# A change to a kernel

A Trainium2 kernel in raw Bass. Each change is traced through the code before it is run; then its result is given, and at the end why.

## The inputs

From the reference program:

~~~python
D_MODEL = 1024
BATCH = 1
SEQ = 256
DEPTH = 2
BLOCK_Q = 128
N_BRANCHES = 4
BRANCH_WIDTH = 256
A_HEADS = 4
A_DIM = 64
IDX_HEADS = 4
IDX_DIM = 64
TOPK_MAX = 256
MLA_HEADS = 4
MLA_Q_RANK = 256
MLA_KV_RANK = 128
MLA_NOPE = 64
MLA_ROPE = 32
MLA_V = 64
ROPE_THETA = 10000.0
SB_HEADS = 4
SB_DIM = 64
DIFF_HEADS = 4
DIFF_QK = 32
DIFF_V = 2 * DIFF_QK
N_ALIBI_HEADS = A_HEADS + DIFF_HEADS
D_FF = 2816
N_EXPERTS = 8
TOP_K = 2
D_FF_EXPERT = 3584
EPS = 1e-6
IN_SIZES = (
    A_HEADS * A_DIM, A_DIM, A_DIM,
    IDX_HEADS * IDX_DIM, IDX_DIM, IDX_HEADS,
    MLA_Q_RANK, MLA_KV_RANK, MLA_ROPE,
    SB_HEADS * SB_DIM, SB_HEADS * SB_DIM, SB_HEADS * SB_DIM,
    DIFF_HEADS * 2 * DIFF_QK, DIFF_HEADS * 2 * DIFF_QK, DIFF_HEADS * DIFF_V,
    N_BRANCHES * D_MODEL,
)
IN_COLS = sum(IN_SIZES)
kernel_name = 'hybrid_dsa_mla_stickbreak_diff_moe_block'
f32 = jnp.float32
_drawn_inputs = setup_inputs
def setup_inputs(seed: int = 0) -> dict:
    key = jax.random.key(seed)
    ks = iter(jax.random.split(key, 32))
    def nrm(shape, scale):
        return jax.random.normal(next(ks), shape, f32) * scale
    def gain(shape):
        return 1.0 + nrm(shape, 0.02)
    L, D = DEPTH, D_MODEL
    nd, nm = (DEPTH + 1) // 2, DEPTH // 2
    return {
        'x': nrm((BATCH, SEQ, D), 1.0),
        'c': nrm((BATCH, D), 1.0),
        'positions': jax.random.randint(next(ks), (BATCH, 1), 0, SEQ, dtype=jnp.int32) + jnp.arange(SEQ, dtype=jnp.int32)[None, :],
        'ada_w': nrm((L, D, 6 * D), 0.5 * D ** -0.5),
        'ada_b': nrm((L, 6 * D), 0.02),
        'norm1_g': gain((L, D)),
        'norm2_g': gain((L, D)),
        'w_in': nrm((L, D, IN_COLS), D ** -0.5),
        'mla_q_norm_g': gain((L, MLA_Q_RANK)),
        'mla_kv_norm_g': gain((L, MLA_KV_RANK)),
        'mla_w_uq': nrm((L, MLA_Q_RANK, MLA_HEADS * (MLA_NOPE + MLA_ROPE)), MLA_Q_RANK ** -0.5),
        'mla_w_ukv': nrm((L, MLA_KV_RANK, MLA_HEADS * (MLA_NOPE + MLA_V)), MLA_KV_RANK ** -0.5),
        'diff_lq1': nrm((L, DIFF_QK), 0.1),
        'diff_lk1': nrm((L, DIFF_QK), 0.1),
        'diff_lq2': nrm((L, DIFF_QK), 0.1),
        'diff_lk2': nrm((L, DIFF_QK), 0.1),
        'diff_norm_g': gain((L, DIFF_V)),
        'w_branch': nrm((L, N_BRANCHES, BRANCH_WIDTH, D), BRANCH_WIDTH ** -0.5),
        'w_out': nrm((L, D, D), D ** -0.5),
        'ffn_w1': nrm((nd, D, D_FF), D ** -0.5),
        'ffn_w3': nrm((nd, D, D_FF), D ** -0.5),
        'ffn_w2': nrm((nd, D_FF, D), D_FF ** -0.5),
        'router_w': nrm((nm, D, N_EXPERTS), D ** -0.5),
        'router_b': nrm((nm, N_EXPERTS), 0.01),
        'moe_w1': nrm((nm, N_EXPERTS, D, D_FF_EXPERT), D ** -0.5),
        'moe_w3': nrm((nm, N_EXPERTS, D, D_FF_EXPERT), D ** -0.5),
        'moe_w2': nrm((nm, N_EXPERTS, D_FF_EXPERT, D), D_FF_EXPERT ** -0.5),
        'final_norm_g': gain((D,)),
    }
def setup_inputs(seed=0):
    import zlib
    import numpy as np
    out = dict(_drawn_inputs(seed))
    spreads = {}
    factors = {'norm2_g': 3.413,
     'mla_q_norm_g': 8.0,
     'mla_kv_norm_g': 6.727,
     'diff_lq1': 3.845,
     'diff_lk1': 2.756,
     'diff_lq2': 7.334,
     'diff_lk2': 3.299,
     'diff_norm_g': 4.951,
     'router_b': 11.997,
     'final_norm_g': 9.801}
    for name, (base, spread) in spreads.items():
        noise = np.random.default_rng([zlib.crc32(name.encode()), seed]).standard_normal(out[name].shape)
        drawn = base * np.exp(spread * noise) if base else spread * noise
        out[name] = __import__('jax').numpy.asarray(drawn.astype(out[name].dtype))
    for name, factor in factors.items():
        out[name] = (out[name] * factor).astype(out[name].dtype)
    return out
~~~

## The kernel

This version passes the check below. Parts that the changes do not touch are left out, as marked.

~~~python
import math
from contextlib import ExitStack
import concourse.bass as bass
from concourse import mybir
from concourse.alu_op_type import AluOpType as ALU
P = 128
D = 1024
KB = D // P
SEQ = 256
TB = SEQ // P
L = 2
COLS = 256
HEADS = 4
EXPERTS = 8
TOPK = 64
D_FF = 2816
FFE = 3584
FG = D_FF // COLS
# ... lines 19 to 33 left out
ROW = {"ada_b": 0, "norm1": 48, "norm2": 56, "qn": 64, "kvn": 66, "c": 67, "final": 75, "diff": 83,
       "lq1": 84, "lk1": 85, "lq2": 86, "lk2": 87, "one_minus_lam": 88, "lam_init": 89}
NROW = 90
ATT = [("C", h) for h in range(4)] + [("B", i) for i in range(3)] + [("D", i) for i in range(6)] \
    + [("A", i) for i in range(3)]
NATT = len(ATT)
NSM = NATT - 4
BRANCH_ORDER = ("C", "B", "D", "A")
BRANCH_N = {"A": 0, "B": 1, "C": 2, "D": 3}
def head_cols(unit):
    b, i = unit
    if b == "D":
        return (0, 128, range(4 * i, 4 * i + 4)) if i < 2 else (128, 256, range(2 * (i - 2), 2 * (i - 2) + 2))
# ... lines 47 to 65 stand in the diff
ADA_ORDER = list(range(8, 24)) + list(range(8))
# ... lines 67 to 72 left out
MIX_CHUNKS = [c for u in UNITS for c in chunks_of(u)]
FFN_CHUNKS = ["w1_0", "w3_0"]
for _i in range(1, FG):
    FFN_CHUNKS += [f"w1_{_i}", f"w3_{_i}", f"w2_{_i - 1}"]
FFN_CHUNKS.append(f"w2_{FG - 1}")
CHUNKS = MIX_CHUNKS + FFN_CHUNKS
NMIX = len(MIX_CHUNKS)
SPLITS = CHUNKS
RAW = 3
HALVES = 4
# ... lines 83 to 91 left out
def trunk(nc, a, out):
# ... lines 93 to 97 left out
    with ctx:
        def sem(name):
            return ctx.enter_context(nc.semaphore(name))
# ... lines 101 to 103 left out
        C = {n: const[:, lo:hi] for n, (lo, hi) in CONST.items()}
        xT = sb("xT", [P, KB, SEQ])
        htmp = sb("htmp", [P, KB, SEQ])
        hh = sb("hh", [P, KB, SEQ], f32r)
        hl = sb("hl", [P, KB, SEQ], f32r)
# ... lines 109 to 111 left out
        adav = sb("adav", [P, 48])
        cond = sb("cond", [P, KB])
        hscale = sb("hscale", [P, KB])
        rstd = sb("rstd", [P, SEQ])
# ... lines 116 to 118 left out
        def mx(name, shape, dt=f32):
            return sb(name, shape, dt, mix)
        shi = mx("shi", [P, HALVES, 1024], f32r)
        slo = mx("slo", [P, HALVES, 1024], f32r)
        gates = mx("gates", [P, 32, SEQ])
# ... lines 124 to 126 left out
        aqT = mx("aqT", [P, 2, SEQ])
        akT = mx("akT", [P, SEQ])
# ... lines 129 to 136 stand in the diff
        dvt = mx("dvt", [P, TB, 256])
        mqT = mx("mqT", [96, HEADS, SEQ])
        mkT = mx("mkT", [96, HEADS, SEQ])
        mvt = mx("mvt", [P, TB, 256])
# ... lines 141 to 147 stand in the diff
        prob = mx("prob", [P, 2, 512])
        diag = mx("diag", [P, 2, 512])
        pT = mx("pT", [P, 2, 512])
        score = mx("score", [P, 384])
        work = mx("work", [P, 384])
# ... lines 153 to 159 stand in the diff
        SCB, TPB, YB = 2, 4, 6
# ... lines 161 to 175 left out
        split_used = [sem(f"split_used{i}") for i in range(HALVES)]
        acc_full = sem("acc_full")
# ... lines 178 to 180 left out
        squares = sem("squares")
# ... lines 182 to 184 left out
        h_ready = sem("h_ready")
        h_high = sem("h_high")
        h_split = sem("h_split")
        q_roped = sem("q_roped")
        k_roped = sem("k_roped")
        lat_squares = sem("lat_squares")
# ... lines 191 to 207 left out
        gates_ready = sem("gates_ready")
        part_used = sem("part_used")
# ... lines 210 to 215 stand in the diff
        x_fed = sem("x_fed")
# ... lines 217 to 231 left out
        def half_place(c, half):
            h = 2 * SPLITS.index(c) + half
            return h % HALVES, h // HALVES, n_of(2 * len(SPLITS), HALVES, h % HALVES)
        def width(c):
            return {"ik": 132, "ak": 192, "ckv": 192}.get(c, COLS)
        def wait_unit(eng, unit, l):
            c = last_of_unit(unit)
            if c is None:
                eng.wait_ge(acc_full, l * len(SIGNALLED) + SIGNALLED.index(unit) + 1)
            else:
                u, before, total = half_place(c, 1)
                eng.wait_ge(split_used[u], l * total + before + 1)
        def bank_of(unit):
            i = UNITS.index(unit)
            return i % 2, i // 2, n_of(len(UNITS), 2, i % 2)
        def wait_acc_free(eng, unit, l):
            b, before, total = bank_of(unit)
            eng.wait_ge(acc_free[b], l * total + before)
            return ps[b]
        def wait_drained(eng, unit, l):
            b, before, total = bank_of(unit)
            eng.wait_ge(acc_free[b], l * total + before + 1)
# ... lines 254 to 268 left out
        def read_out(ins, unit):
            ins.then_inc(acc_free[bank_of(unit)[0]], 1)
        def split_high(act, c, l):
            slot, arrived, total = raw_place(c)
            n = 4 * width(c)
            for half in range(2):
                u, before, used = half_place(c, half)
                if half == 0:
                    act.wait_ge(raw_full[slot], l * total + arrived)
                act.wait_ge(split_used[u], l * used + before)
                act.copy(shi[:, u, 0:n], raw[:, slot, half * n:(half + 1) * n]).then_inc(hi_done, 1)
        def split_low(dve, c, l):
            slot, _, _ = raw_place(c)
            n = 4 * width(c)
            for half in range(2):
                u, _, _ = half_place(c, half)
                h = 2 * SPLITS.index(c) + half
                dve.wait_ge(hi_done, l * 2 * len(SPLITS) + h + 1)
                dve.tensor_tensor(slo[:, u, 0:n], raw[:, slot, half * n:(half + 1) * n],
                                  shi[:, u, 0:n].bitcast(f32), ALU.subtract).then_inc(split_full[u], 1)
# ... lines 289 to 385 left out
        EUNITS = [(0, 0), (0, 1)]
# ... lines 387 to 489 left out
        def _(pe):
# ... lines 491 to 507 left out
            with pe.Fori(0, L) as l:
                def chunk_product(unit, c, parts):
                    acc = wait_acc_free(pe, unit, l)
                    w = width(c)
                    first = True
# ... lines 513 to 521 stand in the diff
                                    ins = three(acc[:, o0:o1], whi, wlo, hh[:, k, :], hl[:, k, :],
                                                first, k == KB - 1)
# ... lines 524 to 528 left out
                        ins.then_inc(split_used[u], 1)
# ... lines 530 to 539 left out
                def ada(acc, sums):
                    for n, chunk in enumerate(sums):
                        for j in range(2):
# ... lines 543 to 562 stand in the diff
                        pe.wait_ge(first_summed, 8)
                        carry(pe)
                        pe.wait_ge(ada_summed, l * ADA_HALVES)
                        ada(acc, [ada_first[:, n, :] for n in range(8)])
# ... lines 567 to 573 stand in the diff
                        mm(acc[:, 0:2], C["ones"][0:32, :], small[0:32, 0:2], start=True, stop=True).then_inc(acc_full, 1)
                    elif name == "mla_stats":
                        acc = wait_acc_free(pe, name, l)
# ... lines 577 to 583 stand in the diff
                            pe.wait_ge(small_w_loaded, 32 * (l + 1))
# ... lines 585 to 590 left out
                        ins.then_inc(acc_full, 1)
# ... lines 592 to 624 left out
                    elif name[:2] == "wb":
# ... lines 626 to 630 left out
                        for k in range(2):
# ... lines 632 to 639 left out
                            if q == 3:
                                ins.then_inc(split_used[u], 1)
# ... lines 642 to 651 stand in the diff
                    ins.then_inc(pe_order, 1)
                    pe.wait_ge(pe_order, rows_no[0])
                rows_no = [0]
                def index_scores(i):
                    b, before, total = sc_place(f"I{i}")
                    pe.wait_ge(sc_free[b], l * total + before)
                    if i == 0:
                        wait_drained(pe, "iq", l)
# ... lines 660 to 762 left out
                for t in range(NATT + 2):
# ... lines 764 to 769 left out
                    if t >= 2:
# ... lines 771 to 778 stand in the diff
                                c = f"w{1 + 2 * n}_{g}"
# ... lines 780 to 782 left out
                                for half in range(2):
                                    u, before, _ = half_place(c, half)
                                    pe.wait_ge(split_full[u], before + 1)
# ... lines 786 to 791 stand in the diff
                                                        k == 0 and j == 0, k == KB - 1)
                                    ins.then_inc(split_used[u], 1)
                        if g >= 1:
                            pe.wait_ge(glu_split, g)
                            for j in range(2):
                                u, before, _ = half_place(f"w2_{g - 1}", j)
                                pe.wait_ge(split_full[u], before + 1)
                                for m in range(KB):
                                    ins = three(ps[4 + m // 2][:, (m % 2) * 256:(m % 2) * 256 + 256],
                                                shi[:, u, m * 128:(m + 1) * 128], slo[:, u, m * 128:(m + 1) * 128],
# ... lines 802 to 810 stand in the diff
# ... lines 811 to 831 left out
            with pe.Fori(0, npass) as p:
# ... lines 833 to 852 left out
                with pe.Fori(0, EXPERTS) as e:
# ... lines 854 to 905 left out
                    for q in range(4):
                        if q >= 2:
                            pe.wait_ge(x_added, it * 4 + q - 1)
                        for j in range(2):
                            m = 2 * q + j
                            ins = mm(ps[6 + q % 2][:, j * 256:(j + 1) * 256], ysb[:, m * 128:(m + 1) * 128],
# ... lines 912 to 919 stand in the diff
# ... lines 920 to 927 left out
        def _(act):
            A = act.activation
            step_no = [0]
            def step(ins):
                step_no[0] += 1
                ins.then_inc(act_order, 1)
                act.wait_ge(act_order, step_no[0])
            for b in (0, 2):
                act.wait_ge(x_turned, b + 1)
                act.copy(xT[:, 2 * b:2 * b + 2, :].rearrange("p k s -> p (k s)"), ps[b][:]).then_inc(x_kept, 1)
            act.wait_ge(rope_arg, 1)
            A(sinT[64:96, :], sinT[64:96, :], ACT.Sin).then_inc(rope_ready, 1)
            A(cosT[64:96, :], cosT[64:96, :], ACT.Sin, bias=C["half_pi"][64:96, :], scale=-1.0).then_inc(rope_ready, 1)
            act.wait_ge(x_kept, 4)
            with act.Fori(0, L) as l:
                split_to = [0]
                def advance(c):
                    want = min(SPLITS.index(c) + 2, NMIX)
# ... lines 946 to 962 stand in the diff
# ... lines 963 to 969 left out
                    elif name == "cq":
                        step(act.copy(cqT[:].rearrange("p k s -> p (k s)"), acc[:]))
# ... lines 972 to 978 stand in the diff
                                   ACT.Copy, scale=64 ** -0.5), name)
# ... lines 980 to 1004 left out
                def unit(name):
                    for c in chunks_of(name):
# ... lines 1007 to 1012 stand in the diff
# ... lines 1013 to 1053 left out
                def branch_out(br):
                    n = BRANCH_ORDER.index(br)
                    y = ps[YB + n % 2]
                    if br == "D":
                        act.wait_ge(y_float, l + 1)
                        act.copy(yh[:, n, :], tmpA[:]).then_inc(y_high, 1)
                    else:
# ... lines 1061 to 1074 stand in the diff
                for name in PRE[PRE.index("ada_a") + 1:]:
# ... lines 1076 to 1079 left out
                for t in range(NATT + 2):
# ... lines 1081 to 1086 left out
                    if 1 <= t <= NATT:
# ... lines 1088 to 1117 stand in the diff
                            to[0] += 1
                    for g in range(FG + 1):
                        if g < FG:
# ... lines 1121 to 1123 left out
                            act.wait_ge(split_used[u], before + 1)
                            b = (2 * g) % 4
                            A(prob[:, g % 2, :], ps[b][:], ACT.Silu).then_inc(up_free[b], 1)
# ... lines 1127 to 1144 left out
            with act.Fori(0, npass) as p:
# ... lines 1146 to 1153 left out
                with act.Fori(0, EXPERTS) as e:
# ... lines 1155 to 1187 left out
                    act.wait_ge(e_used[u], it * N3 + before + 1)
# ... lines 1189 to 1196 stand in the diff
            for n in range(4):
# ... lines 1198 to 1200 left out
        def _(dve):
            step_no = [0]
            def step(ins):
                step_no[0] += 1
                ins.then_inc(vec_order, 1)
                dve.wait_ge(vec_order, step_no[0])
# ... lines 1207 to 1218 left out
            STT(cosT[R, :], sinT[R, :], -1.0, sinT[R, :], ALU.mult, ALU.max).then_inc(rope_arg, 1)
            for b in (1, 3):
# ... lines 1221 to 1226 stand in the diff
                split_to = [0]
                def advance(c):
                    want = min(SPLITS.index(c) + 2, NMIX)
# ... lines 1230 to 1252 stand in the diff
                        i = 16 + 8 * int(name[4:])
# ... lines 1254 to 1268 left out
                    elif name == "rotk":
# ... lines 1270 to 1274 left out
                        TT(mkT[R, :, :], krr[R, :].unsqueeze(1).broadcast_to([32, HEADS, SEQ]),
                           tmpA[R, 0:256].unsqueeze(1).broadcast_to([32, HEADS, SEQ]), ALU.add).then_inc(k_roped, 1)
                def unit(name):
# ... lines 1278 to 1283 stand in the diff
                        dve.wait_ge(relu_used, 3 * l + 2)
                    t, keys, heads = (0, 128, (0, 2, 1, 3)) if i == 0 else (1, 256, (i - 1, i + 1))
                    dst = score[:, 0:128] if i == 0 else score[:, 128:384]
                    for n, h in enumerate(heads):
                        before = C["causal"][:, 256 - keys:256] if h == 0 else dst
                        ins = STT(dst, prob[:, i % 2, n * keys:(n + 1) * keys], iw[:, t, h:h + 1], before,
                                  ALU.mult, ALU.add)
                        if n < len(heads) - 1:
                            step(ins)
                    ins.then_inc(relu_used, 1)
# ... lines 1294 to 1356 left out
                def low_of_branch(br):
# ... lines 1358 to 1360 left out
                    TT(yl[:, n, :], y, yh[:, n, :].bitcast(f32), ALU.subtract).then_inc(y_split, 1)
# ... lines 1362 to 1364 left out
                TT(small[0:32, 0:2], pv[0:32, ROW["lq1"]:ROW["lq1"] + 4:2], pv[0:32, ROW["lk1"]:ROW["lk1"] + 4:2],
# ... lines 1366 to 1372 stand in the diff
                    for i in range(8):
                        dve.wait_ge(first_full[i % RAW], 16 * (i // RAW + 1))
                        w = raw[:, i % RAW, :].rearrange("p (k n) -> p k n", k=KB)
                        for k in range(KB):
# ... lines 1377 to 1382 left out
                            if k < KB - 1:
# ... lines 1384 to 1393 stand in the diff
                advance("iq")
# ... lines 1395 to 1420 left out
                wait_drained(dve, "dstats", l)
                step(dve.reciprocal(tmpA[:], tmpA[:]))
# ... lines 1423 to 1465 stand in the diff
                            to[0] += 1
                    for g in range(FG + 1):
                        if g < FG:
# ... lines 1469 to 1473 left out
                            dve.wait_ge(split_used[u], before + 1)
                            TT(diag[:, g % 2, :], prob[:, g % 2, :], ps[b + 1][:], ALU.mult).then_inc(up_free[b + 1], 1)
                        if g >= 1:
                            ahead(f"w2_{g - 1}")
                        if g < FG:
# ... lines 1479 to 1489 stand in the diff
            lg = rt[:, 16:32].rearrange("p (t e) -> p t e", t=TB)
# ... lines 1491 to 1595 left out
        def _(pool):
            step_no = [0]
            pool.memset(rows[:], 0.0).then_inc(rows_cleared, 1)
            with pool.Fori(0, L) as l:
# ... lines 1600 to 1604 left out
                def step(ins):
                    step_no[0] += 1
                    ins.then_inc(pool_order, 1)
                    pool.wait_ge(pool_order, step_no[0])
# ... lines 1609 to 1615 left out
                def sum_ada(i, half, acc, base):
                    h = ada_place(i, half)
                    w = ada_raw[:, h % 2]
                    pool.wait_ge(ada_full[h % 2], 16 * (base * (ADA_HALVES // 2) + h // 2 + 1))
                    carry(pool)
                    step(pool.tensor_tensor(w, w, cond[:, 4 * half:4 * half + 4].unsqueeze(2)
                                            .broadcast_to([P, 4, COLS]), ALU.mult))
                    step(pool.tensor_tensor(w[:, 0:2, :], w[:, 0:2, :], w[:, 2:4, :], ALU.add))
                    if half == 0:
                        ins = pool.tensor_tensor(acc, w[:, 0, :], w[:, 1, :], ALU.add)
                    else:
                        step(pool.tensor_tensor(w[:, 0, :], w[:, 0, :], w[:, 1, :], ALU.add))
                        pool.wait_ge(ada_summed, base * ADA_HALVES + h)
                        carry(pool)
# ... lines 1630 to 1643 stand in the diff
                load_ada(1, l, l)
# ... lines 1645 to 1648 left out
                for i in range(4):
                    pool.wait_ge(z_soft, 4 * l + i + 1)
                    carry(pool)
                    strictly_causal(prob[:, i % 2, :]).then_inc(z_masked, 1)
# ... lines 1653 to 1655 left out
                    if i < 2:
# ... lines 1657 to 1671 stand in the diff
# ... lines 1672 to 1724 left out
~~~

## The check

Each version is built for the chip and then run in the instruction-level simulator with its race detector on. The run must end, and the outputs must be finite and agree with the reference within bounds. A version can fail by a data race, a semaphore race, a deadlock, NaN or inf, wrong values, a read of memory that it has not written, or a refusal by the build. The simulator fills memory that was never written with NaN and refuses most reads of bytes that still belong to an earlier tile.

## Change 1, to the kernel above

~~~diff
--- before.py
+++ after.py
@@ -47,19 +47,23 @@
     return (0, 128, (0, 2, 1, 3)) if i == 0 else (128, 256, (i - 1, i + 1))
 PRE = ["params", "stats1", "lam", "ada_a", "iq", "ik", "cq", "ckv", "@I0", "sq", "@I1", "sk", "@I2", "mla_stats"]
 FILL = {0: ["sv", "uq01", "uk01"], 1: ["dq", "uq23", "uk23"], 2: ["dk", "rot01", "rot23"],
-        3: ["dv", "rotk", "aq", "uv"], 4: ["ak", "gate0", "adar0"]}
-_g = 1
-for _t in range(5, NATT + 2):
-    FILL[_t] = [f"gate{_g}"]
+        3: ["dv", "rotk", "aq", "uv"], 4: ["ak"]}
+GATES = [f"gate{4 * BRANCH_N[b] + i}" for b in BRANCH_ORDER for i in range(4)]
+_g = 0
+for _t in range(4, NATT + 2):
+    FILL.setdefault(_t, []).append(GATES[_g])
     _g += 1
-    if _t in (7, 15):
-        FILL[_t].append(f"gate{_g}")
+    if _t in (7, 13):
+        FILL[_t].append(GATES[_g])
         _g += 1
-    if _t in (8, 12, 16):
-        FILL[_t].append(f"adar{_t // 4 - 1}")
 assert _g == 16
-FILL[NATT].append("dstats")
-POST = [f"wb{n}_{q}" for n in BRANCH_ORDER for q in range(4)] + [f"wo{i}" for i in range(4)] + ["stats2"]
+for _i, _t in enumerate((5, 8, 11, 14)):
+    FILL[_t].append(f"adar{_i}")
+FILL[15] += ["wbC_0", "wbC_1", "wbC_2", "wbC_3"]
+FILL[16] += ["dstats", "wbB_0", "wbB_1"]
+FILL[17] += ["wbB_2", "wbB_3"]
+SIGMOIDS = {12: "CB", 16: "D"}
+POST = [f"wb{n}_{q}" for n in "DA" for q in range(4)] + [f"wo{i}" for i in range(4)] + ["stats2"]
 UNITS = [u for u in PRE if u[0] != "@"] + [u for t in sorted(FILL) for u in FILL[t]]
 UNITS += POST
 assert len(set(UNITS)) == len(UNITS)
@@ -129,8 +133,10 @@
         avt = mx("avt", [P, TB, 64])
         cqT = mx("cqT", [P, 2, SEQ])
         ckvT = mx("ckvT", [P, SEQ])
-        krT = mx("krT", [P, SEQ])
-        krr = mx("krr", [P, SEQ])
+        part0 = mx("part0", [P, 2, SEQ])
+        part1 = mx("part1", [P, 2, SEQ])
+        krT = part1[:, 0, :]
+        krr = part1[:, 1, :]
         sqT = mx("sqT", [P, 2, SEQ])
         skT = mx("skT", [P, 2, SEQ])
         svt = mx("svt", [P, TB, 256])
@@ -141,7 +147,7 @@
         uq = mx("uq", [P, 2, 384])
         ukv = mx("ukv", [P, 512])
         ada_raw = mx("ada_raw", [P, 2, 4, COLS])
-        ada_sum = htmp[:, 0:4, :]
+        ada_sum = htmp
         ada_first = gates[:, 0:8, :]
         yh = mx("yh", [P, 4, 512], f32r)
         yl = mx("yl", [P, 4, 512], f32r)
@@ -153,7 +159,7 @@
         cosT = mx("cosT", [P, SEQ])
         sinT = mx("sinT", [P, SEQ])
         tmpA = mx("tmpA", [P, 512])
-        small = mx("small", [P, 64])
+        small = mx("small", [P, 48])
         dqT, dkT = iqT, cqT
         gh, gl = yh, yl
         ps = [ctx.enter_context(nc.psum_tensor(f"ps{i}", [P, 512], f32)) for i in range(8)]
@@ -210,6 +216,7 @@
         merged = sem("merged")
         m_high = sem("m_high")
         m_split = sem("m_split")
+        down_done = sem("down_done")
         up_free = [sem(f"up_free{i}") for i in range(4)]
         glu_high = sem("glu_high")
         glu_split = sem("glu_split")
@@ -513,9 +520,14 @@
                     for half in range(2):
                         u, before, total = half_place(c, half)
                         pe.wait_ge(split_full[u], l * total + before + 1)
-                        for (o0, o1), kind, (c0, c1), t in parts:
+                        for n, ((o0, o1), kind, (c0, c1), t) in enumerate(parts):
                             for kk in range(4):
                                 k = 4 * half + kk
+                                if n == 0 and k % 2 == 0:
+                                    if c == "iq":
+                                        pe.wait_ge(h_split, 8 * l + k // 2 + 1)
+                                    if c == "wo0":
+                                        pe.wait_ge(m_split, 4 * l + k // 2 + 1)
                                 whi = shi[:, u, kk * w + c0:kk * w + c1]
                                 wlo = slo[:, u, kk * w + c0:kk * w + c1]
                                 if kind == "feat":
@@ -543,20 +555,23 @@
                             ins = mm(acc[:, 2 * n + j:2 * n + j + 1], chunk[:, j * 128:(j + 1) * 128],
                                      C["ones"][:, 0:1], start=True, stop=True)
                     ins.then_inc(acc_full, 1)
-                def stats(unit, norm):
-                    acc = wait_acc_free(pe, unit, l)
-                    for k in range(KB):
-                        if k % 4 == 0:
-                            pe.wait_ge(squares, l * 4 + 2 * norm + k // 4 + 1)
+                def stats(acc, norm, i):
+                    pe.wait_ge(squares, 8 * l + 4 * norm + i + 1)
+                    for k in (2 * i, 2 * i + 1):
                         ins = mm(acc[:, 0:256], C["ones"], htmp[:, k, :], start=k == 0, stop=k == KB - 1)
-                    ins.then_inc(acc_full, 1)
+                    if i == 3:
+                        ins.then_inc(acc_full, 1)
                 def unit(name):
                     if name == "params":
                         acc = wait_acc_free(pe, name, l)
                         pe.wait_ge(rows_loaded, (l + 1) * 14 * 16)
                         pe.transpose(acc[:, 0:P], rows[:], C["ident"]).then_inc(acc_full, 1)
-                    elif name in ("stats1", "stats2"):
-                        stats(name, int(name[-1]) - 1)
+                    elif name == "stats1":
+                        acc = wait_acc_free(pe, name, l)
+                        for i in range(4):
+                            stats(acc, 0, i)
+                    elif name == "stats2":
+                        stats(ps[YB], 1, 3)
                     elif name == "ada_a":
                         acc = wait_acc_free(pe, name, l)
                         carry(pe)
@@ -567,7 +582,7 @@
                     elif name[:4] == "adar":
                         acc = wait_acc_free(pe, name, l)
                         pe.wait_ge(ada_summed, l * ADA_HALVES + 8 * (int(name[4:]) + 1))
-                        ada(acc, [ada_sum[:, n, :] for n in range(4)])
+                        ada(acc, [ada_sum[:, 4 * (int(name[4:]) % 2) + n, :] for n in range(4)])
                     elif name == "lam":
                         acc = wait_acc_free(pe, name, l)
                         pe.wait_ge(lamprod_ready, l + 1)
@@ -577,7 +592,7 @@
                         pe.wait_ge(lat_squares, l + 1)
                         mm(acc[:, 0:256], C["ones"], tmpA[:, 0:256], start=True, stop=False)
                         mm(acc[:, 0:256], C["ones"], tmpA[:, 256:512], start=False, stop=True)
-                        mm(acc[:, 256:512], C["ones"], krT[:, :], start=True, stop=True).then_inc(acc_full, 1)
+                        mm(acc[:, 256:512], C["ones"], krT, start=True, stop=True).then_inc(acc_full, 1)
                     elif name[:2] == "uq":
                         acc = wait_acc_free(pe, name, l)
                         if name == "uq01":
@@ -642,10 +657,6 @@
                         if q < 3:
                             ins.then_inc(acc_full, 1)
                     else:
-                        if name == "iq":
-                            pe.wait_ge(h_split, 4 * l + 2)
-                        if name == "wo0":
-                            pe.wait_ge(m_split, 4 * (l + 1))
                         chunk_product(name, name, PARTS.get(name, two))
                 def other_rows(ins):
                     rows_no[0] += 1
@@ -771,8 +782,9 @@
                         values(t - 2)
                 for name in POST:
                     unit(name)
+                    if name[:2] == "wo" and name != "wo0":
+                        stats(ps[YB], 1, int(name[2]) - 1)
                 with pe.If(l < 1):
-                    pe.wait_ge(h_split, 4)
                     for g in range(FG + 1):
                         if g < FG:
                             for n in range(2):
@@ -786,6 +798,8 @@
                                     for j in range(2):
                                         for kk in range(4):
                                             k = 4 * half + kk
+                                            if g == 0 and n == 0 and j == 0 and k % 2 == 0:
+                                                pe.wait_ge(h_split, 4 + k // 2 + 1)
                                             o = kk * COLS + j * 128
                                             ins = three(ps[b][:, j * 256:(j + 1) * 256], shi[:, u, o:o + 128],
                                                         slo[:, u, o:o + 128], hh[:, k, :], hl[:, k, :],
@@ -802,9 +816,11 @@
                                                 gh[:, (g - 1) % 2, j * 256:(j + 1) * 256],
                                                 gl[:, (g - 1) % 2, j * 256:(j + 1) * 256],
                                                 g == 1 and j == 0 and m % 2 == 0, g == FG and j == 1)
+                                    if g == FG and j == 1 and m in (1, 3, 5):
+                                        ins.then_inc(down_done, 1)
                                 ins.then_inc(split_used[u], 1)
                 pe.sem_clear(pe_order)
-            pe.wait_ge(h_split, 8)
+            pe.wait_ge(h_ready, 16)
             pe.wait_ge(mixer_over, 3)
             for t in range(TB):
                 for b in range(2):
@@ -912,8 +928,8 @@
                                      selT[:, e, :], start=True, stop=True)
                         ins.then_inc(scattered, 1)
             for k in range(KB):
-                if k % 4 == 0:
-                    pe.wait_ge(squares, 4 * L + k // 4 + 1)
+                if k % 2 == 0:
+                    pe.wait_ge(squares, 8 * L + k // 2 + 1)
                 ins = mm(ps[0][:, 0:256], C["ones"], htmp[:, k, :], start=k == 0, stop=k == KB - 1)
             ins.then_inc(acc_full, 1)
             pe.wait_ge(f_scaled, 1)
@@ -946,17 +962,16 @@
                     while split_to[0] < want:
                         split_high(act, SPLITS[split_to[0]], l)
                         split_to[0] += 1
-                def squares_of_x():
-                    for half in range(2):
-                        ks = slice(4 * half, 4 * half + 4)
-                        A(htmp[:, ks, :], xT[:, ks, :], ACT.Square).then_inc(squares, 1)
+                def squares_of_x(i):
+                    A(htmp[:, 2 * i:2 * i + 2, :], xT[:, 2 * i:2 * i + 2, :], ACT.Square).then_inc(squares, 1)
                 def std(unit):
                     wait_unit(act, unit, l)
-                    read_out(A(rstd[:], ps[bank_of(unit)[0]][:, 0:256], ACT.Sqrt, bias=C["eps"], scale=1.0 / D), unit)
+                    acc = ps[YB] if unit == "stats2" else ps[bank_of(unit)[0]]
+                    read_out(A(rstd[:], acc[:, 0:256], ACT.Sqrt, bias=C["eps"], scale=1.0 / D), unit)
                 def high_of_h(norm):
-                    for half in range(2):
-                        ks = slice(4 * half, 4 * half + 4)
-                        act.wait_ge(h_ready, 4 * l + 2 * norm + half + 1)
+                    for i in range(4):
+                        ks = slice(2 * i, 2 * i + 2)
+                        act.wait_ge(h_ready, 8 * l + 4 * norm + i + 1)
                         act.copy(hh[:, ks, :], htmp[:, ks, :]).then_inc(h_high, 1)
                 def drain(name):
                     acc = ps[bank_of(name)[0]]
@@ -972,7 +987,7 @@
                         read_out(A(tmpA[:], acc[:], ACT.Square), name)
                     elif name == "ckv":
                         act.copy(ckvT[:], acc[:, 0:256])
-                        A(krT[:], acc[:, 0:256], ACT.Square).then_inc(lat_squares, 1)
+                        A(krT, acc[:, 0:256], ACT.Square).then_inc(lat_squares, 1)
                         read_out(act.copy(krr[64:96, :], acc[64:96, 256:512]), name)
                     elif name in ("sq", "aq"):
                         read_out(A((sqT if name == "sq" else aqT)[:].rearrange("p k s -> p (k s)"), acc[:],
@@ -1007,6 +1022,14 @@
                         advance(c)
                     if name in ACT_DRAINS or name[:4] == "gate":
                         drain(name)
+                def sigmoids(branches):
+                    for br in branches:
+                        last = 4 * BRANCH_ORDER.index(br) + 4
+                        for b in range(2):
+                            mine = [u for u in GATES[:last] if bank_of(u)[0] == b]
+                            wait_drained(act, max(mine, key=UNITS.index), l)
+                        b = 8 * BRANCH_N[br]
+                        A(gates[:, b:b + 8, :], gates[:, b:b + 8, :], ACT.Sigmoid).then_inc(gates_ready, 1)
                 def relu(i):
                     n = f"I{i}"
                     b, _, _ = sc_place(n)
@@ -1061,14 +1084,16 @@
                         last = max(t for t in range(NATT) if ATT[t][0] == br)
                         act.wait_ge(values_done, l * NATT + last + 1)
                         act.copy(yh[:, n, :], y[:]).then_inc(y_high, 1)
-                act.wait_ge(x_fed, 8 * l)
-                squares_of_x()
+                for i in range(4):
+                    act.wait_ge(x_fed, 4 * l + i + 1)
+                    squares_of_x(i)
                 std("stats1")
                 act.wait_ge(params_ready, l + 1)
                 carry(act)
                 with act.If(l < 1):
                     A(cond[:], pv[:, ROW["c"]:ROW["c"] + KB], ACT.Silu).then_inc(cond_ready, 1)
-                advance("iq")
+                split_high(act, SPLITS[0], l)
+                split_to[0] = 1
                 wait_unit(act, "lam", l)
                 read_out(A(small[:, 2:4], ps[bank_of("lam")[0]][:, 0:2], ACT.Exp), "lam")
                 high_of_h(0)
@@ -1088,30 +1113,30 @@
                         stage2(t - 1)
                     if t >= 3 and ATT[t - 3][0] != (ATT + [("", 0)])[t - 2][0] and ATT[t - 3][0] in "CB":
                         branch_out(ATT[t - 3][0])
+                    if t in SIGMOIDS:
+                        sigmoids(SIGMOIDS[t])
                     if t == NATT - 1:
                         act.wait_ge(values_done, l * NATT + t - 2)
                         A(tmpA[:], ps[YB + 0][:], ACT.Square).then_inc(y_squared, 1)
                 branch_out("D")
-                for b in range(2):
-                    wait_drained(act, [u for u in UNITS if u[:4] == "gate" and bank_of(u)[0] == b][-1], l)
-                for n, br in enumerate(BRANCH_ORDER):
-                    b = BRANCH_N[br]
-                    A(gates[:, 8 * b:8 * b + 8, :], gates[:, 8 * b:8 * b + 8, :], ACT.Sigmoid).then_inc(gates_ready, 1)
-                    if n == 1:
-                        branch_out("A")
+                branch_out("A")
+                sigmoids("A")
                 for name in POST:
                     unit(name)
                     if name[:3] == "wbA":
                         q = int(name[4])
                         act.wait_ge(merged, 4 * l + q + 1)
                         act.copy(hh[:, 2 * q:2 * q + 2, :], htmp[:, 2 * q:2 * q + 2, :]).then_inc(m_high, 1)
-                    if name == "wo3":
-                        wait_drained(act, "wo3", l)
-                        squares_of_x()
+                    if name[:2] == "wo":
+                        if name == "wo3":
+                            with act.If(l < 1):
+                                split_high(act, SPLITS[NMIX], 0)
+                        wait_drained(act, name, l)
+                        squares_of_x(int(name[2]))
                 std("stats2")
-                high_of_h(1)
                 with act.If(l < 1):
-                    to = [NMIX]
+                    high_of_h(1)
+                    to = [NMIX + 1]
                     def ahead(c):
                         while to[0] < min(SPLITS.index(c) + 2, len(SPLITS)):
                             split_high(act, SPLITS[to[0]], 0)
@@ -1189,8 +1214,8 @@
                     act.wait_ge(scattered, 4 * it)
                     act.copy(ysb[:, 0:512], ps[4][:]).then_inc(y_kept, 1)
             act.wait_ge(x_added, npass * (4 * EXPERTS))
-            for half in range(2):
-                ks = slice(4 * half, 4 * half + 4)
+            for i in range(4):
+                ks = slice(2 * i, 2 * i + 2)
                 A(htmp[:, ks, :], xT[:, ks, :], ACT.Square).then_inc(squares, 1)
             act.wait_ge(acc_full, L * len(SIGNALLED) + 1)
             A(rstd[:], ps[0][:, 0:256], ACT.Sqrt, bias=C["eps"], scale=1.0 / D).then_inc(f_std, 1)
@@ -1221,6 +1246,7 @@
                 dve.wait_ge(x_turned, b + 1)
                 dve.tensor_copy(xT[:, 2 * b:2 * b + 2, :].rearrange("p k s -> p (k s)"), ps[b][:]).then_inc(x_kept, 1)
             dve.wait_ge(x_kept, 4)
+            dve.sem_inc(x_fed, 4)
             dve.sem_clear(vec_order)
             step_no[0] = 0
             with dve.Fori(0, L) as l:
@@ -1230,23 +1256,21 @@
                     while split_to[0] < want:
                         split_low(dve, SPLITS[split_to[0]], l)
                         split_to[0] += 1
-                def scale_x(unit):
-                    wait_drained(dve, unit, l)
-                    step(dve.reciprocal(rstd[:], rstd[:]))
-                    for half in range(2):
-                        ks = slice(4 * half, 4 * half + 4)
-                        step(TT(htmp[:, ks, :], xT[:, ks, :], rstd[:].unsqueeze(1).broadcast_to([P, 4, SEQ]), ALU.mult))
-                def modulate(norm, shift, scale, gain):
+                def normed(norm, shift, scale, gain, low):
                     step(STT(hscale[:], adav[:, scale:scale + KB], 1.0, pv[:, gain:gain + KB], ALU.add, ALU.mult))
-                    for half in range(2):
-                        for m in range(4 * half, 4 * half + 4):
-                            ins = TS(htmp[:, m, :], htmp[:, m, :], hscale[:, m:m + 1], adav[:, shift + m:shift + m + 1],
-                                     ALU.mult, ALU.add)
-                        ins.then_inc(h_ready, 1)
-                    for half in range(2):
-                        ks = slice(4 * half, 4 * half + 4)
-                        dve.wait_ge(h_high, 4 * l + 2 * norm + half + 1)
-                        TT(hl[:, ks, :], htmp[:, ks, :], hh[:, ks, :].bitcast(f32), ALU.subtract).then_inc(h_split, 1)
+                    for i in range(5):
+                        if i < 4:
+                            ks = slice(2 * i, 2 * i + 2)
+                            step(TT(htmp[:, ks, :], xT[:, ks, :], rstd[:].unsqueeze(1).broadcast_to([P, 2, SEQ]),
+                                    ALU.mult))
+                            for m in (2 * i, 2 * i + 1):
+                                ins = TS(htmp[:, m, :], htmp[:, m, :], hscale[:, m:m + 1],
+                                         adav[:, shift + m:shift + m + 1], ALU.mult, ALU.add)
+                            ins.then_inc(h_ready, 1)
+                        if low and i >= 1:
+                            ks = slice(2 * i - 2, 2 * i)
+                            dve.wait_ge(h_high, 8 * l + 4 * norm + i)
+                            TT(hl[:, ks, :], htmp[:, ks, :], hh[:, ks, :].bitcast(f32), ALU.subtract).then_inc(h_split, 1)
                 def drain(name):
                     acc = ps[bank_of(name)[0]]
                     if name[:4] == "adar":
@@ -1278,6 +1302,33 @@
                     for c in chunks_of(name):
                         advance(c)
                     drain(name)
+                    if name[:2] == "wb":
+                        gated(name)
+                def gated(name):
+                    q, n = int(name[4]), BRANCH_ORDER.index(name[2])
+                    part = (part0, part1)[q % 2]
+                    m = htmp[:, 2 * q:2 * q + 2, :]
+                    g = gates[:, 8 * BRANCH_N[name[2]] + 2 * q:8 * BRANCH_N[name[2]] + 2 * q + 2, :]
+                    acc = ps[bank_of(name)[0]][:].rearrange("p (m s) -> p m s", m=2)
+                    if q == 0:
+                        dve.wait_ge(gates_ready, 4 * l + n + 1)
+                    wait_unit(dve, name, l)
+                    if n == 0:
+                        read_out(TT(m, acc, g, ALU.mult), name)
+                        return
+                    if n == 3 and q >= 2:
+                        dve.wait_ge(merged, 4 * l + q - 1)
+                    elif n > 1 or q >= 2:
+                        dve.wait_ge(part_used, 8 * l + 4 * (n - 1) + q - 1)
+                    read_out(TT(part[:], acc, g, ALU.mult), name)
+                    if n == 3:
+                        wait_drained(dve, name, l)
+                        dve.wait_ge(part_used, 8 * l + 4 + q + 1)
+                        TT(m, m, part[:], ALU.add).then_inc(merged, 1)
+                def low_of_merged(q):
+                    dve.wait_ge(m_high, 4 * l + q + 1)
+                    TT(hl[:, 2 * q:2 * q + 2, :], htmp[:, 2 * q:2 * q + 2, :],
+                       hh[:, 2 * q:2 * q + 2, :].bitcast(f32), ALU.subtract).then_inc(m_split, 1)
                 def index(i):
                     wait_sc_drained(dve, f"I{i}", l)
                     if i == 2:
@@ -1366,7 +1417,8 @@
                    ALU.mult).then_inc(lamprod_ready, 1)
                 TT(small[:, 6:7], pv[:, ROW["diff"]:ROW["diff"] + 1],
                    pv[:, ROW["one_minus_lam"]:ROW["one_minus_lam"] + 1], ALU.mult).then_inc(params_ready, 1)
-                scale_x("stats1")
+                wait_drained(dve, "stats1", l)
+                step(dve.reciprocal(rstd[:], rstd[:]))
                 with dve.If(l < 1):
                     dve.wait_ge(cond_ready, 1)
                     added = 0
@@ -1384,10 +1436,12 @@
                                 ins.then_inc(first_order, 1)
                                 added += 1
                         ins.then_inc(first_summed, 1)
+                split_low(dve, SPLITS[0], l)
+                split_to[0] = 1
                 wait_unit(dve, "ada_a", l)
                 read_out(TT(adav[:, 0:16], ps[bank_of("ada_a")[0]][:, 0:16], pv[:, 0:16], ALU.add), "ada_a")
                 wait_drained(dve, "ada_a", l)
-                modulate(0, 0, 8, ROW["norm1"])
+                normed(0, 0, 8, ROW["norm1"], True)
                 wait_drained(dve, "lam", l)
                 step(TT(small[:, 4:5], small[:, 3:4], small[:, 2:3], ALU.subtract))
                 step(TT(small[:, 5:6], small[:, 4:5], pv[:, ROW["lam_init"]:ROW["lam_init"] + 1], ALU.subtract))
@@ -1423,43 +1477,35 @@
                 STT(tmpA[:], ps[YB][:], small[:, 6:7], tmpA[:], ALU.mult, ALU.mult).then_inc(y_float, 1)
                 low_of_branch("D")
                 low_of_branch("A")
-                parts = 0
                 for name in POST:
                     unit(name)
-                    if name[:2] == "wb":
-                        q, n = int(name[4]), BRANCH_ORDER.index(name[2])
-                        g = gates[:, 8 * BRANCH_N[name[2]] + 2 * q:8 * BRANCH_N[name[2]] + 2 * q + 2, :]
-                        acc = ps[bank_of(name)[0]][:].rearrange("p (m s) -> p m s", m=2)
-                        if q == 0:
-                            dve.wait_ge(gates_ready, 4 * l + n + 1)
-                        wait_unit(dve, name, l)
-                        if n == 0:
-                            read_out(TT(htmp[:, 2 * q:2 * q + 2, :], acc, g, ALU.mult), name)
-                        else:
-                            if parts >= 10:
-                                dve.wait_ge(merged, 4 * l + parts - 9)
-                            elif parts >= 2:
-                                dve.wait_ge(part_used, 8 * l + parts - 1)
-                            read_out(TT(prob[:, parts % 2, :].rearrange("p (m s) -> p m s", m=2), acc, g, ALU.mult), name)
-                            parts += 1
                     if name[:3] == "wbA":
                         q = int(name[4])
-                        dve.wait_ge(m_high, 4 * l + q + 1)
-                        TT(hl[:, 2 * q:2 * q + 2, :], htmp[:, 2 * q:2 * q + 2, :],
-                           hh[:, 2 * q:2 * q + 2, :].bitcast(f32), ALU.subtract).then_inc(m_split, 1)
+                        if q >= 1:
+                            low_of_merged(q - 1)
+                        if q == 3:
+                            low_of_merged(3)
                     if name[:2] == "wo":
                         acc = ps[bank_of(name)[0]]
                         i = int(name[2])
+                        if name == "wo3":
+                            with dve.If(l < 1):
+                                split_low(dve, SPLITS[NMIX], 0)
                         wait_unit(dve, name, l)
                         for j in range(2):
                             m = 2 * i + j
                             ins = STT(xT[:, m, :], acc[:, j * 256:(j + 1) * 256], adav[:, 16 + m:17 + m], xT[:, m, :],
                                       ALU.mult, ALU.add)
                         read_out(ins, name)
-                scale_x("stats2")
-                modulate(1, 24, 32, ROW["norm2"])
+                wait_drained(dve, "stats2", l)
+                step(dve.reciprocal(rstd[:], rstd[:]))
+                before_norm = step_no[0]
+                with dve.If(l > 0):
+                    normed(1, 24, 32, ROW["norm2"], False)
+                step_no[0] = before_norm
                 with dve.If(l < 1):
-                    to = [NMIX]
+                    normed(1, 24, 32, ROW["norm2"], True)
+                    to = [NMIX + 1]
                     def ahead(c):
                         while to[0] < min(SPLITS.index(c) + 2, len(SPLITS)):
                             split_low(dve, SPLITS[to[0]], 0)
@@ -1479,11 +1525,16 @@
                             dve.wait_ge(glu_high, g + 1)
                             TT(gl[:, g % 2, :], diag[:, g % 2, :], gh[:, g % 2, :].bitcast(f32), ALU.subtract) \
                                 .then_inc(glu_split, 1)
-                    u, before, _ = half_place(f"w2_{FG - 1}", 1)
-                    dve.wait_ge(split_used[u], before + 1)
                     for m in range(KB):
-                        STT(xT[:, m, :], ps[4 + m // 2][:, (m % 2) * 256:(m % 2) * 256 + 256], adav[:, 40 + m:41 + m],
-                            xT[:, m, :], ALU.mult, ALU.add).then_inc(x_fed, 1)
+                        if m == KB - 2:
+                            u, before, _ = half_place(f"w2_{FG - 1}", 1)
+                            dve.wait_ge(split_used[u], before + 1)
+                        elif m % 2 == 0:
+                            dve.wait_ge(down_done, m // 2 + 1)
+                        ins = STT(xT[:, m, :], ps[4 + m // 2][:, (m % 2) * 256:(m % 2) * 256 + 256],
+                                  adav[:, 40 + m:41 + m], xT[:, m, :], ALU.mult, ALU.add)
+                        if m % 2 == 1:
+                            ins.then_inc(x_fed, 1)
                 dve.sem_clear(vec_order)
                 step_no[0] = 0
             dve.nop().then_inc(mixer_over, 1)
@@ -1630,14 +1681,14 @@
                         ins = pool.tensor_tensor(acc, acc, w[:, 0, :], ALU.add)
                     ins.then_inc(ada_summed, 1)
                 def mixer_ada(i):
-                    if i in (8, 12, 16, 20):
+                    if i in (8, 16, 20):
                         if i == 8:
-                            pool.wait_ge(h_split, 4 * l + 2)
-                        else:
-                            wait_unit(pool, f"adar{i // 4 - 3}", l)
+                            pool.wait_ge(h_split, 8 * l + 4)
+                        elif i >= 16:
+                            wait_unit(pool, f"adar{i // 4 - 4}", l)
                         carry(pool)
                     for half in range(2):
-                        sum_ada(i, half, ada_sum[:, i % 4, :], l)
+                        sum_ada(i, half, ada_sum[:, i % 8, :], l)
                         if ada_place(i, half) + 2 < 32:
                             load_ada(ada_place(i, half) + 2, l, l)
                 load_ada(0, l, l)
@@ -1657,15 +1708,13 @@
                         mixer_ada(10 + i)
                 for i in range(12, 24):
                     mixer_ada(i)
-                parts = 0
-                for n in range(1, 4):
+                for n in range(1, 3):
                     for q in range(4):
                         wait_drained(pool, f"wb{BRANCH_ORDER[n]}_{q}", l)
                         m = htmp[:, 2 * q:2 * q + 2, :]
-                        pool.tensor_tensor(m, m, prob[:, parts % 2, :].rearrange("p (m s) -> p m s", m=2), ALU.add) \
-                            .then_inc(merged if n == 3 else part_used, 1)
-                        parts += 1
+                        pool.tensor_tensor(m, m, (part0, part1)[q % 2][:], ALU.add).then_inc(part_used, 1)
                 with pool.If(l < 1):
+                    pool.wait_ge(merged, 4)
                     load_ada(32, 0, 1)
                     load_ada(33, 0, 1)
                     for i in range(8):
~~~

### Trace

1. Hunks in order.
 - Tables: `FILL`, `GATES`, `SIGMOIDS`, `POST`. Gates now go in branch order C, B, D, A, the `adar` units move, and the `wbC` and `wbB` units move from `POST` into `FILL[15..17]`.
 - Buffers: `part0` and `part1` are new; `krT` and `krr` become views of `part1`; `ada_sum` is all of `htmp`; `small` shrinks to 48.
 - `down_done` is new.
 - PE: `h_split` and `m_split` waits per pair of k; `stats` by quarters, with stats2 in `ps[YB]`; `adar` reads half of `htmp` by parity; `down_done` increments; `h_ready` 16 and `squares` 8L+.
 - ACT: squares and high parts by quarters, `sigmoids`, early first splits.
 - DVE: `sem_inc(x_fed, 4)`, `normed`, `gated`, `low_of_merged`, `x_fed` per pair.
 - Pool: `mixer_ada` waits, merges of B and D only, wait on `merged` 4.

2. Unit indices, needed for banks. `PRE` has 11 units (0–10). `FILL[0..3]` has 3+3+3+4 units (11–23). After that: ak 24, g0 25, g1 26, adar0 27, g2 28, g3 29, g4 30, g5 31, adar1 32, g6 33, g7 34, g8 35, adar2 36, g9 37, g10 38, g11 39, g12 40, adar3 41, g13 42, wbC 43–46, g14 47, dstats 48, wbB_0 49, wbB_1 50, g15 51, wbB_2 52, wbB_3 53, wbD 54–57, wbA 58–61, wo 62–65, stats2 66. The bank is the parity. The gate count is 14 trips plus 2, so `assert _g == 16` holds.

3. Quarter counters. `squares`: 8 a layer, waits 8l+4·norm+i+1, final 8L+1..4; consistent. `h_ready`: 4+4 a layer, 16 after two layers. `h_high` and `h_split`: 8 in layer 0, 4 in layer 1; the waits reach 8l+4 at norm 0 and 5..8 in the FFN; consistent. `x_fed`: 4 from `dve.sem_inc(x_fed, 4)`, 4 from the FFN; ACT waits 1..4, then 5..8. All close.

4. Do the two `normed(1, ...)` branches upset `vec_order`? Each has 1+4 steps, and `step_no[0] = before_norm` makes both branches start at the same number; exactly one runs. Closed.

5. `htmp` as eight sums. i=8..11 fill 0..3, i=12..15 fill 4..7, i=16 waits for adar0, i=20 for adar1. PE reads `4 * (int(name[4:]) % 2) + n`. Slots match. The first write waits `h_split` 8l+4, after which the printed norm-0 writers and readers of `htmp` are finished. The wbC products overwrite `htmp` after wbC_0 reports, and PE ran adar3 (41) before that; the Trainium skill says MATMULs complete in program order. Closed.

6. stats2 in `ps[6]`. Does branch D still sit there? The last D read is `STT(tmpA[:], ps[YB][:], ...)`, ahead of `low_of_branch("D")` on DVE. The wait in the wb unit that would order this before PE's stats is left out. The later chain through the wbA drains and wo0 is also behind it on DVE: `merged` is signalled after those lines, and wo0 needs `m_split`. Closed by that chain.

7. Sigmoids. At t=12 branches C and B need g0..g7, filled by t=10; at t=16 D needs g8..g11, filled by t=13; A runs after the loop. Both parities occur in the first four gates (25, 26, 28, 29), so `max` has an argument. Closed.

8. `part0`/`part1`. `krr` is last read in rotk at t=3, by the instruction that raises `k_roped`, long before wbB_1 writes `part1` at t=16. For n=1, q=2, `part_used` must be 8l+1; for n=2, q=0, 8l+3; for n=3, q=2, `merged` 4l+1, and so on. Each names the earlier reader of the same half. Pool's `merged` 4 wait covers the last read of `gates[0:8]` before the next ada sums. Closed.

9. Chunk slots with wbB split around g15. The split buffer has `HALVES = 4`, so two chunks. In `half_place`, `h = 2 * SPLITS.index(c) + half` and the slot is `h % HALVES`, so chunks whose indices differ by two share both slots. The body of `chunks_of` is left out. However, the wb body loops `for k in range(2)` and releases slots only under `if q == 3:`, so one chunk serves the four units of a branch; PE needs it at q=0. With it listed at its first unit, the tail of `MIX_CHUNKS` is g13, wbC, g14, wbB, g15, wbD, wbA. Thus wbD reuses the slots of wbB.

10. Is wbC harmless? The chunk is held from wbC_0 to wbC_3 with no other chunk's unit between. At wbC_0, `advance` splits wbC and g14, g14 taking g13's slots. At g14, it wants wbB, which needs wbC released by wbC_3. PE runs wbC_3 before g14 and needs only wbC_1 drained, which DVE does ahead of its own g14. No cycle.

11. Is wbB, with g15 between wbB_1 and wbB_2, harmless as well?
 - ACT at wbB_0: `want = min(SPLITS.index(c) + 2, NMIX)` splits wbB and g15; g15 takes g14's slots, which PE has released.
 - ACT at g15: `unit` runs `advance(c)` for each chunk, and only then `drain(name)`. `want` is now index(g15)+2, so `split_high(act, wbD, l)` is called.
 - There, `act.wait_ge(split_used[u], l * used + before)` asks for the release by the previous user of slot u, which is wbB. That increment comes only from wbB_3.

12. Can PE reach wbB_3 while ACT waits? PE runs g15 (51, bank 1) once wbB_0 is drained by DVE, since its chunk is already split. Then wbB_2 (52, bank 0) runs once wbB_1 (50) is drained, also by DVE earlier. Then wbB_3 (53) needs bank 1 again: `eng.wait_ge(acc_free[b], l * total + before)` counts the drain of g15. A gate is drained by ACT: `if name in ACT_DRAINS or name[:4] == "gate": drain(name)`, which follows the blocked `advance`.

13. Could another engine break the ring? DVE at g15 also calls `advance`, and `split_low` for wbD waits for `hi_done` from ACT, so DVE stops there too. Pool waits for wbB drains and increments neither `split_used` nor an ACT drain. ACT issues its waits in order and cannot reach the g15 drain. So ACT waits for wbB_3, and wbB_3 waits for ACT's drain of g15. No timing avoids this; it happens at l=0.

14. Could the left-out lines alter it? `wait_acc_free` at the head of each wb unit (lines 626–630) is left out, but `acc = ps[bank_of(name)[0]]` in `gated` shows that wbB_3 uses the rotating bank that g15 occupies. The chunk order is the one remaining inference; listing at q=0 is what the old consecutive `POST` order also fits.

15. Remaining places. `down_done` 1..3 precede the read of banks 4..6, and the last pair waits for the final `split_used`. The early first FFN split before wo3 takes slots of wo2, which PE releases without ACT: `wait_drained` on wo2 was already passed. New operands stay in SBUF or PSUM legal for DVE and ACT; Pool touches only SBUF. The SBUF total cannot be formed from the printed lines; growth is about 2 KiB a partition.

16. Forecast: no earlier certain fault stands. The version should stop in layer 0 at FILL[17], with ACT splitting wbD ahead of draining gate g15 while PE holds wbB's slots until wbB_3.

Verdict before the run: it deadlocks (chance of passing: 6 in 100).

### Result

The version deadlocked.

~~~text
DeadlockException: Deadlock detected!
simulate(): machine quiescent with 46 timeline(s) still parked — deadlock:
  core 0 I-10146: parked on SemWait { wait: SyncWait { sync_type: semaphore, id: 128, ant_name: Some("acc_free0"), wait_mode: sem_ge_reg, wait_value: None, wait_reg: Some("Pool_tmp_10143") }, receive_overhead_ns: 35 }
  core 0 I-3319: parked on SemWait { wait: SyncWait { sync_type: semaphore, id: 129, ant_name: Some("acc_free1"), wait_mode: sem_ge_reg, wait_value: None, wait_reg: Some("PE_tmp_3316") }, receive_overhead_ns: 29 }
~~~

## Trying a fix

Steps 11 to 13 found this fault. `PE_tmp_3316` on `acc_free1` fits wbB_3 (unit 53), waiting for gate g15's drain (51). `Pool_tmp_10143` on `acc_free0` likely waits for wbB_2's drain. The repair must place g15 after wbB_3; only `FILL[17]`'s order mixes them.

~~~diff
--- before.py
+++ after.py
@@ -62,5 +62,5 @@
 FILL[15] += ["wbC_0", "wbC_1", "wbC_2", "wbC_3"]
 FILL[16] += ["dstats", "wbB_0", "wbB_1"]
-FILL[17] += ["wbB_2", "wbB_3"]
+FILL[17] = ["wbB_2", "wbB_3"] + FILL[17]
 SIGMOIDS = {12: "CB", 16: "D"}
 POST = [f"wb{n}_{q}" for n in "DA" for q in range(4)] + [f"wo{i}" for i in range(4)] + ["stats2"]
~~~

wbB now takes units 49 to 52 and g15 unit 53. PE can release wbB's slots needing only DVE's drain of wbB_1, while ACT waits at g15 to split wbD. The chunk order, the unit count and every later bank stay the same. The remaining risk is a fault after this point that the deadlock hid, such as a race in the merges or stats2, a left-out use of `small`, or a semaphore count in layer 1. Chance of passing: 77 in 100.

The patched version passed the check.

The run confirms that the deadlock is gone and showed no further fault; nothing was run on a chip. The patch cures the fault with no added wait and gives up only g15's place between wbB_1 and wbB_2. "The repair must place g15 after wbB_3" is too strict: by the code, g15 placed ahead of wbB_0 would also take its drain out of the group. "The chunk order" staying the same rests on left-out `chunks_of`.

## Why change 1 failed

The rule, from the code: a look-ahead placed before a drain must not need a slot whose release needs that drain. Before the change, all wb units stood together in `POST`, after the last gate, so no gate's drain lay inside a group that shares one chunk. A chip would be expected to hang too: the Trainium skill's page on debugging hangs lists unsatisfiable semaphore waits as a cause (not run).

The trace in hindsight. The forecast was right, by the right cause; steps 11 to 13 decided it.

Step 9: "the tail of `MIX_CHUNKS` is g13, wbC, g14, wbB, g15, wbD, wbA" is false, since `POST` puts wo0 to wo3 after wbA. Step 10: "`advance` splits wbC and g14" at wbC_0 is false, since g13's `+ 2` already split wbC; only g14 remained. Step 11: "splits wbB and g15" at wbB_0 is false likewise, as g14 split wbB. The ring stands regardless.

Steps 9 and 14 inferred the chunk's place from left-out `chunks_of`; the pass of the patched version agrees with it. Step 6 met a left-out wait; the pass shows no fault there, but tests that line by no run of its own.

To carry over. When units are reordered so that one with its own chunk falls inside a group sharing one chunk, check whether the look-ahead split ahead of that unit's drain needs the group's slot, and whether the group's release needs that drain.
